# A change to a kernel

A Trainium2 kernel in Tile. Each change is traced through the code before it is run; then its result is given, and at the end why.

## The inputs

From the reference program:

~~~python
D_MODEL = 1024
BATCH = 1
SEQ = 1024
DEPTH = 1
D_FF = 2816
SSM_WIDTH = 512
SSM_GROUP = 16
SSM_GROUPS = SSM_WIDTH // SSM_GROUP
SSM_STATE = 64
DT_MIN = 1e-3
DT_MAX = 1e-1
ATT_HEADS = 8
ATT_HEAD_DIM = 64
ATT_WIDTH = ATT_HEADS * ATT_HEAD_DIM
GRID_W = 64
WIN_H = 8
WIN_W = 16
IN_COLS = SSM_WIDTH + 3 * ATT_WIDTH + 2 * D_MODEL
SPLITS = (SSM_WIDTH,
          SSM_WIDTH + ATT_WIDTH,
          SSM_WIDTH + 2 * ATT_WIDTH,
          SSM_WIDTH + 3 * ATT_WIDTH,
          SSM_WIDTH + 3 * ATT_WIDTH + D_MODEL)
EPS = 1e-6
NEG_INF = -1e30
kernel_name = "hybrid_s5_natten_macaron_encoder"
~~~

The reference program's inputs, by name, type and shape:

~~~text
x: float32 [1, 1024, 1024]
ffn1_norm: float32 [1, 1024]
ffn1_w_gate: float32 [1, 1024, 2816]
ffn1_w_up: float32 [1, 1024, 2816]
ffn1_w_down: float32 [1, 2816, 1024]
mix_norm: float32 [1, 1024]
w_in: float32 [1, 1024, 4096]
ssm_a_re_fwd: float32 [1, 32, 64]
ssm_a_im_fwd: float32 [1, 32, 64]
ssm_log_dt_fwd: float32 [1, 32]
ssm_b_re_fwd: float32 [1, 32, 64, 16]
ssm_b_im_fwd: float32 [1, 32, 64, 16]
ssm_c_re_fwd: float32 [1, 32, 16, 64]
ssm_c_im_fwd: float32 [1, 32, 16, 64]
ssm_a_re_bwd: float32 [1, 32, 64]
ssm_a_im_bwd: float32 [1, 32, 64]
ssm_log_dt_bwd: float32 [1, 32]
ssm_b_re_bwd: float32 [1, 32, 64, 16]
ssm_b_im_bwd: float32 [1, 32, 64, 16]
ssm_c_re_bwd: float32 [1, 32, 16, 64]
ssm_c_im_bwd: float32 [1, 32, 16, 64]
ssm_d: float32 [1, 512]
ssm_w_glu: float32 [1, 512, 512]
ssm_b_glu: float32 [1, 512]
att_rpb: float32 [1, 8, 15, 31]
w_branch_ssm: float32 [1, 512, 1024]
w_branch_att: float32 [1, 512, 1024]
w_out: float32 [1, 1024, 1024]
ffn2_norm: float32 [1, 1024]
ffn2_w_gate: float32 [1, 1024, 2816]
ffn2_w_up: float32 [1, 1024, 2816]
ffn2_w_down: float32 [1, 2816, 1024]
final_norm: float32 [1024]
~~~

## The kernel

This version passes the check below. Parts that the changes do not touch are left out, as marked.

~~~python
import itertools
import math
import concourse.bass as bass
import concourse.tile as tile
from concourse import mybir
F32 = mybir.dt.float32
F32R = mybir.dt.float32r
I32 = mybir.dt.int32
AF = mybir.ActivationFunctionType
ALU = mybir.AluOpType
PSUM = bass.MemoryType.PSUM
DRAM = bass.MemoryType.DRAM
P = 128
# ... lines 14 to 20 stand in the diff
NVEC = 40
WHOLE = slice(0, HALF)
NG = 32
NB = 16
RL = 240
PACE, LEAD = 6, (40, 110)
GELU = (12, 8)
FILL = (36, 6, 6)
# ... lines 29 to 60 stand in the diff
                nc.vector.tensor_tensor(
# ... lines 62 to 71 stand in the diff
class Body:
    def __init__(self, nc, tc, a, out):
        self.nc, self.tc, self.a, self.out = nc, tc, a, out
    def mm(self, out, lhsT, rhs, start=True, stop=True):
        self.nc.tensor.matmul(out, lhsT, rhs, start=start, stop=stop)
    def bank(self, name="ps"):
        return self.psum.tile([P, HALF], F32, tag="ps", name=name, bufs=8)
    def pair(self, dt, name, pool=None, tag="b"):
        pool = pool or self.big
        return [pool.tile([P, HALF], dt, tag=tag, name=f"{name}{i}") for i in (0, 1)]
    def square_add(self, st, h, eng=None):
        nc, n = self.nc, h.shape[1]
        if "acc" not in st:
            st["acc"] = self.const.tile([P, HALF], F32, tag="acc", name="acc", bufs=2)
            nc.scalar.activation(out=st["acc"][:, :n], in_=h, func=AF.Square)
        else:
            sq = self.const.tile([P, HALF], F32, tag="sq", name="sq", bufs=2)
            nc.scalar.activation(out=sq[:, :n], in_=h, func=AF.Square)
            acc = st["acc"][:, :n]
            (eng or nc.gpsimd).tensor_tensor(out=acc, in0=acc, in1=sq[:, :n], op=ALU.add)
# ... lines 92 to 99 left out
    def rstd(self, st, half, then=None, n=HALF, keep=True):
        nc = self.nc
        ps, m = self.bank(), n // P
        for t in range(m):
            self.mm(ps[:, 2 * t : 2 * t + 2], st["acc"][:, t * P : t * P + P], self.ones[:, 0:2])
        new = lambda x: self.const.tile([P, 8], F32, tag=x, name=x, bufs=2)
        y = self.rt[half] = new("rt")
        self.rsqrt(y[:, : 2 * m], ps[:, : 2 * m], new("rtt")[:, : 2 * m], new("rtm")[:, : 2 * m])
        diag = self.const.tile([P, HALF], F32, tag="sq", name="diag", bufs=2)
        for t in range(m):
            nc.vector.tensor_scalar(
                out=diag[:, t * P : t * P + P], in0=self.ident, scalar1=y[:, 2 * t : 2 * t + 1], scalar2=float(NT),
                op0=ALU.mult, op1=ALU.mult,
            )
        def spread():
            ps = self.bank()
            self.mm(ps[:, :n], self.ones, diag[:, :n])
            if keep:
                self.rs[half] = self.const.tile([P, HALF], F32, tag="rs", name="rs", bufs=2)
                nc.scalar.copy(self.rs[half][:, :n], ps[:, :n])
            if then:
                then(self.rs[half] if keep else ps)
# ... lines 122 to 128 stand in the diff
        nc.scalar.activation(out=hi, in_=h[k][half], func=AF.Copy, scale=g)
        nc.vector.scalar_tensor_tensor(
            out=lo, in0=h[k][half], scalar=g, in1=hi.bitcast(F32), op0=ALU.mult, op1=ALU.subtract
        )
        u[0][k][half], u[1][k][half] = hi, lo
    def new_u(self):
        return [[None, None] for _ in range(KD)], [[None, None] for _ in range(KD)]
    def defer(self, n, fn):
        self.later.append([n, fn])
    def poke(self):
        for item in list(self.later):
            item[0] -= 1
            if item[0] <= 0:
                self.later.remove(item)
                item[1]()
    def split(self, hi, lo, x):
        self.nc.scalar.copy(hi, x)
        self.nc.vector.tensor_tensor(out=lo, in0=x, in1=hi.bitcast(F32), op=ALU.subtract)
    def normed(self, h, gcol, u, place):
        sts = [{}, {}]
# ... lines 149 to 163 stand in the diff
        wh, wl = w
        n = len(ks)
        for part, xs in ((wh, (xh, xl)), (wl, (xh,))):
            for i, k in enumerate(ks):
                for j, x in enumerate(xs):
                    for half in halves:
                        st = first and part is wh and i == 0 and j == 0
                        sp = last and part is wl and i == n - 1
                        self.mm(banks[half], part[:, cols(i)], x[k][half], st, sp)
                        yield
# ... lines 174 to 287 stand in the diff
        nc.sync.dma_start(out=raw, in_=self.a["ssm_p"])
        are, aim, ldt = raw[:, 0, :], raw[:, 1, :], raw[:, 2, :]
        count = [0]
        def new():
            count[0] += 1
            return pool.tile([P, NG], F32, tag="sp", name=f"sp{count[0]}", bufs=14)
        def tt(x, y, op, out=None):
            out = new() if out is None else out
            nc.vector.tensor_tensor(out=out, in0=x, in1=y, op=op)
            return out
        def ts(x, s1, op0, s2=None, op1=None, out=None):
# ... lines 299 to 385 left out
        tt(mag, cs, ALU.mult, out=L[:, 0, 1, :])
        tt(mag, sn, ALU.mult, out=L[:, 1, 1, :])
# ... lines 388 to 393 left out
        tt(den, t, ALU.add, out=den)
# ... lines 395 to 398 left out
        tt(u, v, ALU.add, out=u)
        tt(u, t, ALU.mult, out=self.f[:, 0, :])
        tt(ni, are, ALU.mult, out=u)
        tt(nr, aim, ALU.mult, out=v)
        tt(u, v, ALU.subtract, out=u)
        tt(u, t, ALU.mult, out=self.f[:, 1, :])
        yield
        self.rho = keep.tile([P, NG], F32, name="rho")
        tt(mag, mag, ALU.mult, out=mag)
        tt(mag, mag, ALU.mult, out=mag)
        tt(mag, mag, ALU.mult, out=self.rho)
# ... lines 410 to 425 left out
    def ssm_k0(self, q):
# ... lines 427 to 440 left out
        ps = self.bank()[:, :P]
# ... lines 442 to 448 left out
        src = bass.AP(tensor=self.k0s.tensor, offset=self.k0s.offset + q * P * P, ap=[[16 * P + 16, 8], [P, 16], [1, 16]])
# ... lines 450 to 467 left out
        nc, pool, st = self.nc, self.ssm, {}
# ... lines 469 to 487 left out
        lo = pool.tile([P, 2, 2, 8, 16], F32, tag="lo", name="lo", bufs=4)
# ... lines 489 to 501 left out
        st.update(pad=pad, le=le, lo=lo)
        self.ss[b] = st
    def ssm_table(self, b):
        nc, pool, st = self.nc, self.ssm, self.ss[b]
        m = lambda o, x, y, op: nc.vector.tensor_tensor(out=o, in0=x, in1=y, op=op)
        if b % 2 == 0:
# ... lines 508 to 511 left out
            for i in range(7):
                n = 1 << i
                turn = lambda c: self.rot[:, i, c, g4].unsqueeze(2).to_broadcast([P, 4, n])
                old, new = tab[:, :, :, 0:n], tab[:, :, :, n : 2 * n]
# ... lines 516 to 523 left out
        nc, pool, st = self.nc, self.ssm, self.ss[b]
        ps = self.bank()
# ... lines 526 to 532 left out
        ps = self.bank()[0:32, 0 : 2 * P]
# ... lines 534 to 547 left out
    def ssm_loads(self, b):
        nc, pool, st = self.nc, self.ssm, self.ss[b]
# ... lines 550 to 552 left out
        for g in (0, 1):
            src = bass.AP(
# ... lines 555 to 558 left out
        nc, pool, st = self.nc, self.ssm, self.ss[b]
        ps = self.bank().rearrange("p (c g j) -> p c g j", c=2, g=2)
# ... lines 561 to 578 left out
    def ssm_scan(self, b):
        nc, pool, st = self.nc, self.ssm, self.ss[b]
# ... lines 581 to 600 left out
        s2, x2 = f(s), f(ta)
# ... lines 602 to 605 left out
        nc, pool, st = self.nc, self.ssm, self.ss.pop(b)
        ps = self.bank()[:, 0 : 2 * P]
# ... lines 608 to 670 left out
    def ssm_inputs(self, u, pool, side):
        nc, W = self.nc, self.W
        col = lambda i: slice(i * P, i * P + P)
        view = lambda x: x.rearrange("p (c s r) -> p c s r", c=4, s=8)
        waiting = []
        def leave(c, banks):
            z = pool.tile([P, NT], F32, tag="z", name="z", bufs=2)
            zv = z.rearrange("p (s r c) -> p c s r", s=8, r=16)
            for half in (0, 1):
                src, rs = view(banks[half]), view(self.rs[half])
# ... lines 681 to 690 left out
        for c in range(4):
            w = W.next()
            banks = {}
# ... lines 694 to 697 left out
            waiting.append((c, banks))
            if c:
                while self.later:
                    self.poke()
                while waiting:
                    leave(*waiting.pop(0))
            side()
    def gates(self, u):
        nc, W = self.nc, self.W
        for c in range(16):
            w = W.next()
            banks = [self.bank(), self.bank()]
# ... lines 710 to 714 left out
    def values(self, u, V):
        nc, W = self.nc, self.W
        for half in (0, 1):
            banks = [self.bank() for _ in range(4)]
            for q in range(4):
                wh, wl = W.next()
# ... lines 721 to 734 left out
    def heads(self, u):
        nc, W = self.nc, self.W
        box = {}
        def queries_keys(hp, own, stage):
            got = []
            for which in (0, 1):
                w = W.next()
                banks = [self.bank(), self.bank()]
# ... lines 743 to 749 left out
                place = (self.big, "b", None) if own else (self.mix, "qk", 8)
                new = lambda: place[0].tile([P, HALF], F32R, tag=place[1], name="qk", bufs=place[2])
                hi, lo = ([new(), new()] for _ in (0, 1))
                scale = 1.0 if which else -0.125
                for half in (0, 1):
                    t = stage.tile([P, HALF], F32, tag="st", name="qt", bufs=4)
# ... lines 756 to 763 left out
    def attend(self, V, queries_keys, box, y, s, at):
        nc, pool = self.nc, self.mix
        bm = self.bm
        def fill(n):
            for _ in range(n):
                if next(filler, "end") == "end" and not jobs and not loaded:
                    next(ahead, None)
# ... lines 771 to 785 left out
        def soften(h, c, ps):
# ... lines 787 to 789 left out
            f0 = P if c == 0 else 0
# ... lines 791 to 836 left out
        items = [(hp, c) for hp in range(4) for c in range(8)]
        jobs = [(y, self.sd, i, half, 0.5) for i in range(4) for half in (0, 1)]
        jobs += [(at, self.ya, i, half, 1.0) for i in range(3) for half in (0, 1)]
        stage, loaded = {}, []
        end = len(items)
        held, ending = [], iter(())
# ... lines 843 to 845 left out
        ahead = self.merge_ahead(at)
# ... lines 847 to 875 left out
    def bias(self, h):
        nc, pool = self.nc, self.pre
        raw = pool.tile([P, 384], F32, tag="raw", name="raw", bufs=1)
        src = self.a["rpb"][h]
# ... lines 880 to 893 left out
    def gelu(self):
        nc = self.nc
        view = lambda x: x.rearrange("p (t r c) -> p c t r", t=4, r=16)
        ys, fs, qs = {}, {}, {}
        ys[0] = self.ssm_outputs(0)
        yield
        for n in range(9):
            i, j = n // 2, n % 2
            if n < 8:
                if j == 0:
                    if i < 3:
                        ys[i + 1] = self.ssm_outputs(i + 1)
                    fs[i] = [self.tmp.tile([P, HALF], F32, tag="yf", name="yf", bufs=4) for _ in (0, 1)]
# ... lines 907 to 926 left out
    def glu(self, y, held):
        nc, W = self.nc, self.W
        for d in range(4):
            w = W.next()
            banks = [self.bank(), self.bank()]
# ... lines 932 to 938 left out
        for d, half, _ in held:
# ... lines 940 to 955 left out
        for i, (d, half, g) in enumerate(held):
# ... lines 957 to 963 left out
        t = pool.tile([P, HALF], F32, tag="st", name="ft", bufs=4)
# ... lines 965 to 967 left out
        (out, _, i, half, scale), t = got
        nc = self.nc
        hi, lo = (self.big.tile([P, HALF], F32R, tag="b", name="fp") for _ in (0, 1))
# ... lines 971 to 975 left out
    def merge_ahead(self, a):
        W = self.W
        ahead, ba = self.ahead = [W.next(), W.next(1)], {}
        for d in (0, 1):
            banks = [self.bank(), self.bank()]
            col = lambda i: slice((4 + i) * P, (5 + i) * P)
            yield from self.passes(banks, ahead[d], col, *a, range(3), (0, 1), True, False)
            for half in (0, 1):
                ba[d, half] = banks[half]
    def merge(self, s, a):
        nc, W = self.nc, self.W
        mh, ml, g, bs, ended = [], [], {}, {}, []
        def load():
            if loads:
# ... lines 990 to 996 stand in the diff
                    nc.sync.dma_start(out=t, in_=self.gs[8 * i + d, :, hs(half)])
        def scaled(u):
            for i in (0, 1):
                t = g[u[0], i, u[1]]
                nc.vector.tensor_tensor(out=t, in0=t, in1=self.rs[u[1]], op=ALU.mult)
        def sigmoid(u):
# ... lines 1003 to 1005 left out
        def product(x, w, o, half, ks=range(4), ps=None):
            banks = {half: ps or self.bank()}
            col = lambda i: slice((o + ks[i]) * P, (o + ks[i]) * P + P)
            self.run(self.passes(banks, w, col, *x, ks, (half,), 0 in ks, 3 in ks))
            return banks[half]
        loads = [(d, half) for d in range(KD) for half in (0, 1)]
        ready = []
        for _ in range(5):
            load()
        for _ in range(4):
            scaled(ready[0])
            sigmoid(ready.pop(0))
        ahead, ba = self.ahead
        for d in (0, 1):
            for half in (0, 1):
                bs[d, half] = product(s, ahead[d], 0, half)
# ... lines 1022 to 1028 stand in the diff
                ps = bs.pop((d, half)) if d < 2 else product(s, w, 0, half)
                nc.vector.tensor_tensor(out=x, in0=x, in1=ps, op=ALU.mult)
                ps = product(a, w, 4, half, (3,), ba.pop((d, half))) if d < 2 else product(a, w, 4, half)
                nc.vector.tensor_tensor(out=y, in0=y, in1=ps, op=ALU.mult)
                nc.gpsimd.tensor_tensor(out=x, in0=x, in1=y, op=ALU.add)
                while ended:
                    self.split(*ended.pop(0))
                ended.append((hi[half], lo[half], x))
# ... lines 1037 to 1045 left out
    def project(self, m, h, done):
        nc, W = self.nc, self.W
        for half in (0, 1):
            for d in range(KD):
                w = W.next()
                ps = {half: self.bank()}
                self.run(self.passes(ps, w, lambda i: slice(i * P, i * P + P), *m, range(KD), (half,)))
                self.poke()
                nc.vector.tensor_tensor(out=h[d][half], in0=h[d][half], in1=ps[half], op=ALU.add)
                done(d, half)
    def build(self):
# ... lines 1057 to 1060 left out
        ) as psum, tc.manual_schedule():
            self.const, self.big, self.psum = const, big, psum
            self.later, self.rs, self.rt = [], {}, {}
            self.W = W = Weights(nc, wp)
            scratch = lambda name, shape: dram.tile(shape, F32, name=name)
            self.zs = scratch("zs", [NB, P, 2, P])
            self.ys = scratch("ys", [4 * P, NT])
            self.rows = scratch("rows", [NG, 16, RL])
            self.k0s = scratch("k0s", [4, P, P])
            self.gs = scratch("gs", [16, P, NT])
# ... lines 1071 to 1079 stand in the diff
            for k in range(KD):
                nc.sync.dma_start(out=h[k][0], in_=a["x"][k][:, hs(0)])
                if k < 2:
                    W.load(k + 1)
            for k in range(KD):
                nc.sync.dma_start(out=h[k][1], in_=a["x"][k][:, hs(1)])
            self.ident = const.tile([P, P], F32, name="ident")
            nc.sync.dma_start(out=self.ident, in_=a["ident"])
            self.ones = const.tile([P, P], F32, name="ones")
            nc.vector.memset(self.ones, 1.0 / NT)
            self.eps = const.tile([P, 1], F32, name="eps")
# ... lines 1091 to 1114 stand in the diff
                    self.ssm_inputs(um, sp, lambda: (next(g, None), next(g, None), next(g, None)))
                    self.run(g)
                with pool("ssm") as self.ssm:
                    self.ss = {}
                    g = self.ssm_steps()
                    V = []
                    rest = itertools.chain(self.gates(um), self.values(um, V))
                    for n, _ in enumerate(rest):
                        if n % PACE == 0 and not LEAD[0] < n < LEAD[1] and next(g, "end") == "end":
                            break
                    self.run(g)
            yp, s, at = (([[None, None] for _ in range(4)], [[None, None] for _ in range(4)]) for _ in (0, 1, 2))
            with pool("pre") as self.pre:
# ... lines 1128 to 1130 left out
                with pool("glu") as self.tmp:
                    queries_keys, box = self.heads(um)
                    g = self.gelu()
                    next(g)
                    self.bias(0)
                    self.bias(1)
                    rest = itertools.chain(rest, queries_keys(0, True, self.tmp))
                    for n, _ in enumerate(rest):
                        if n > GELU[0] and n % GELU[1] == 0:
                            next(g, None)
                    self.run(g)
# ... lines 1142 to 1154 stand in the diff
                def finish(at, rs):
                    half, sl = spans[at]
                    n = sl.stop - sl.start
                    for k in range(KD):
                        t = h[k][half][:, sl]
                        if at == last:
                            nc.vector.scalar_tensor_tensor(
                                out=t, in0=t, scalar=self.vecs[:, GF + k : GF + k + 1], in1=rs[:, :n],
                                op0=ALU.mult, op1=ALU.mult,
                            )
                        else:
                            nc.gpsimd.tensor_tensor(out=t, in0=t, in1=rs[:, :n], op=ALU.mult)
                        o = half * HALF
                        eng = nc.scalar if at == last and k % 2 else nc.sync
                        eng.dma_start(out=self.out[k][:, o + sl.start : o + sl.stop], in_=t)
                def done2(d, half, sl):
                    t, at = h[d][half][:, sl], spans.index((half, sl))
                    self.square_add(sts[at], t, nc.vector if at else nc.gpsimd)
                    if at < last:
                        nc.scalar.activation(out=t, in_=t, func=AF.Copy, scale=self.vecs[:, GF + d : GF + d + 1])
# ... lines 1175 to 1181 stand in the diff
    import numpy as np
    f = {k: np.asarray(v) for k, v in inputs.items()}
    c = np.ascontiguousarray
    def tiles(w, n=P):
        k, m = w.shape
        return c(w.reshape(k // P, P, m // n, n).transpose(2, 1, 0, 3).reshape(m // n, P, k // P * n))
    a = {}
    x = f["x"][0].reshape(16, 64, 1024).transpose(2, 1, 0)
    a["x"] = c(x.reshape(KD, P, NT))
# ... lines 1191 to 1197 stand in the diff
    a["w_glu"] = tiles(f["ssm_w_glu"][0])
    a["w_br"] = c(np.concatenate([tiles(f["w_branch_ssm"][0]), tiles(f["w_branch_att"][0])], axis=2))
    a["w_out"] = tiles(f["w_out"][0])
    col = lambda v: v.reshape(-1, P).T
    a["vecs"] = c(
        np.concatenate(
            [col(f[n]) for n in ("ffn1_norm", "mix_norm", "ffn2_norm", "final_norm", "ssm_d", "ssm_b_glu")], axis=1
# ... lines 1205 to 1226 left out
def program(nc, arrays):
    a = {
        n: nc.dram_tensor(f"in_{n}", v.shape, mybir.dt.from_np(v.dtype), kind="ExternalInput").ap()
        for n, v in arrays.items()
    }
    out = nc.dram_tensor("out", (KD, P, NT), F32, kind="ExternalOutput").ap()
    with tile.TileContext(nc) as tc:
        Body(nc, tc, a, out).build()
def kernel(**inputs):
    import numpy as np
# ... lines 1237 to 1243 stand in the diff
    return np.ascontiguousarray(y)
~~~

## The check

Each version is built for the chip and then run in the instruction-level simulator with its race detector on. The run must end, and the outputs must be finite and agree with the reference within bounds. A version can fail by a data race, a semaphore race, a deadlock, NaN or inf, wrong values, a read of memory that it has not written, or a refusal by the build. The simulator fills memory that was never written with NaN and refuses most reads of bytes that still belong to an earlier tile. Tile gives a tile its slot at its first write; tiles of one tag take their slots in the order in which the code first writes them, while other ready work may be reordered; a deadlock over slots is found when the kernel is built.

## Change 1, to the kernel above

~~~diff
--- before.py
+++ after.py
@@ -14,7 +14,7 @@
 KD = 8
 NT = 1024
 HALF = 512
-BLOCKS = [2, 2, 3, 3, 3, 3, 3, 3]
+NF = 22
 EPS = 1e-6
 BIG = 1e30
 G1, GM, G2, GF, DS, BG = 0, 8, 16, 24, 32, 36
@@ -29,32 +29,61 @@
 FETCH, RATE, GLU, LATE = 16, (0, 4, 4, 2), 23, 29
 def hs(half):
     return slice(half * HALF, half * HALF + HALF)
+RAWS, PARTS = 4, 8
+FILLED, ACT, TAIL = 7, 26, 3
+FIRST = (1, 2, 6, 7, 5, 4, 3)
+THEN = (1, 6, 2, 7, 5, 4, 3)
 class Weights:
     def __init__(self, nc, pool):
         self.nc, self.pool = nc, pool
-        self.units, self.loaded, self.split, self.at = [], 0, 0, 0
-        self.raw, self.parts = {}, {}
+        self.raws, self.loaded, self.live = [], 0, 0
+        self.units, self.split, self.at = [], 0, 0
+        self.tiles, self.parts, self.pairs = {}, {}, {}
     def plan(self, src):
-        self.units.append(src)
+        self.units.append(("u", len(self.raws)))
+        self.raws.append(src)
+    def plan_pairs(self, pairs, order):
+        for p, q in order:
+            if p not in self.pairs:
+                self.pairs[p] = {"raw": len(self.raws)}
+                self.raws.extend(pairs[p])
+            self.units.append(("p", p, q))
     def load(self, upto):
-        while self.loaded < min(upto, len(self.units)):
-            src = self.units[self.loaded]
+        while self.loaded < min(upto, len(self.raws)) and self.live < RAWS:
+            src = self.raws[self.loaded]
             n = src.shape[1]
-            raw = self.pool.tile([P, 1024], F32, tag="wr", name="wr", bufs=3)
-            if len(src.shape) == 3:
-                n *= src.shape[2]
-                self.nc.sync.dma_start(out=raw[:, :n].rearrange("p (d c) -> p d c", d=src.shape[1]), in_=src)
-            else:
-                self.nc.sync.dma_start(out=raw[:, :n], in_=src)
-            self.raw[self.loaded] = (raw, n)
+            raw = self.pool.tile([P, 1024], F32, tag="wr", name="wr", bufs=RAWS)
+            self.nc.sync.dma_start(out=raw[:, :n], in_=src)
+            self.tiles[self.loaded] = raw
             self.loaded += 1
-    def prepare(self, upto):
-        nc = self.nc
-        while self.split < min(upto, len(self.units)):
-            self.load(self.split + 1)
-            raw, n = self.raw.pop(self.split)
-            hi = self.pool.tile([P, 1024], F32R, tag="wh", name="wh", bufs=4)
-            lo = self.pool.tile([P, 1024], F32R, tag="wl", name="wl", bufs=4)
+            self.live += 1
+    def drop(self, i):
+        del self.tiles[i]
+        self.live -= 1
+    def blocks(self, p):
+        st = self.pairs[p]
+        if "S" in st:
+            return
+        i = st["raw"]
+        self.load(i + 2)
+        x, y = self.tiles[i], self.tiles[i + 1]
+        a11, a12, a21, a22 = x[:, :HALF], x[:, HALF:], y[:, :HALF], y[:, HALF:]
+        s1, s2, s4 = (self.spool.tile([P, HALF], F32, tag="ws4", name="ws", bufs=6) for _ in range(3))
+        m = lambda o, u, v, op: self.nc.gpsimd.tensor_tensor(out=o, in0=u, in1=v, op=op)
+        m(s1, a21, a22, ALU.add)
+        m(s2, s1, a11, ALU.subtract)
+        m(a21, a11, a21, ALU.subtract)
+        m(s4, a12, s2, ALU.subtract)
+        st["S"] = {1: a11, 6: s2, 2: a12, 7: a21, 5: s1, 4: a22, 3: s4}
+        st["left"] = {0: {1, 2}, 1: {4, 7}}
+    def prepare_one(self):
+        nc, u = self.nc, self.units[self.split]
+        if u[0] == "u":
+            i = u[1]
+            self.load(i + 1)
+            raw = self.tiles[i]
+            n = self.raws[i].shape[1]
+            hi, lo = (self.pool.tile([P, 1024], F32R, tag="wp", name="wp", bufs=PARTS) for _ in (0, 1))
             cuts = [0, P, n] if self.split < 2 else [0, n]
             for a, b in zip(cuts, cuts[1:]):
                 nc.scalar.copy(hi[:, a:b], raw[:, a:b])
@@ -62,10 +91,41 @@
                     out=lo[:, a:b], in0=raw[:, a:b], in1=hi[:, a:b].bitcast(F32), op=ALU.subtract
                 )
             self.parts[self.split] = (hi, lo)
-            self.split += 1
-            self.load(self.split + 3)
+            self.drop(i)
+        else:
+            p, q = u[1:]
+            self.blocks(p)
+            st = self.pairs[p]
+            src = st["S"][q]
+            t = self.pool.tile([P, 1024], F32R, tag="wp", name="wp", bufs=PARTS)
+            hi, lo = t[:, :HALF], t[:, HALF:]
+            nc.scalar.copy(hi, src)
+            nc.vector.tensor_tensor(out=lo, in0=src, in1=hi.bitcast(F32), op=ALU.subtract)
+            self.parts[self.split] = (hi, lo)
+            for i, left in st["left"].items():
+                if q in left:
+                    left.remove(q)
+                    if not left:
+                        self.drop(st["raw"] + i)
+        self.split += 1
+        self.load(len(self.raws))
+        if u[0] == "p":
+            for v in self.units[self.split : self.split + 3]:
+                if v[0] == "p" and self.loaded >= self.pairs[v[1]]["raw"] + 2:
+                    self.blocks(v[1])
+    def cost(self, i):
+        return 2 if self.units[i][0] == "u" else 1
+    def prepare(self, upto):
+        while self.split < min(upto, len(self.units)):
+            self.prepare_one()
+    def fill(self, parts):
+        while self.split < len(self.units):
+            if sum(self.cost(i) for i in range(self.at - 1, self.split + 1)) > parts:
+                break
+            self.prepare_one()
     def next(self, ahead=2):
-        self.prepare(self.at + 1 + ahead)
+        if ahead is not None:
+            self.prepare(self.at + 1 + ahead)
         got = self.parts.pop(self.at)
         self.at += 1
         return got
@@ -122,7 +182,7 @@
         self.defer(1, spread)
     def enter(self, h, k, half, gcol, u, pool, tag):
         nc = self.nc
-        n = 16 if tag == "act" else None
+        n = ACT if tag == "act" else None
         hi = pool.tile([P, HALF], F32R, tag=tag, name="uh", bufs=n)
         lo = pool.tile([P, HALF], F32R, tag=tag, name="ul", bufs=n)
         g = self.vecs[:, gcol + k : gcol + k + 1]
@@ -149,15 +209,11 @@
         def parts(d, half):
             self.enter(h, d, half, gcol, u, *place[half])
         def done(d, half):
-            if half == 0 and d:
-                parts(d - 1, 0)
+            if d:
+                parts(d - 1, half)
             self.square_add(sts[half], h[d][half])
             if d == KD - 1:
-                if half == 0:
-                    parts(d, 0)
-                else:
-                    for k in range(KD):
-                        parts(k, 1)
+                parts(d, half)
                 self.defer(2, lambda: self.rstd(sts[half], half))
         return done
     def passes(self, banks, w, cols, xh, xl, ks, halves=(0, 1), first=True, last=True):
@@ -174,114 +230,204 @@
     def run(self, gen):
         for _ in gen:
             pass
-    def plan_ffn(self, W, wg, wu, wd):
-        f0, pend = 0, []
-        for n in BLOCKS:
-            for i in range(n):
-                W.plan(wg[f0 + i])
-                W.plan(wu[f0 + i])
-                if i == (f0 == BLOCKS[0]):
-                    for src in pend:
-                        W.plan(src)
-            cols = slice(f0 * 256, (f0 + n) * 256)
-            pend = [wd[d][:, cols] for d in range(4)] if n > 1 else [wd[:, :, cols].rearrange("d p c -> p d c")]
-            f0 += n
-        for src in pend:
-            W.plan(src)
-    def ffn(self, h, uh, ul, done, spans, fresh=False):
+    def plan_ffn(self, W, name, wg, wu, wd, plain):
+        for f in range(plain):
+            W.plan(wg[f])
+            W.plan(wu[f])
+        fs = range(plain, NF)
+        order = [((name, f), q) for q in FIRST for f in fs[:2]] + [((name, f), q) for f in fs[2:] for q in THEN]
+        W.plan_pairs({(name, f): (wu[f], wg[f]) for f in fs}, order)
+        for half in (0, 1):
+            for f in range(NF):
+                W.plan(wd[f])
+    def scale(self, x, k, half, gcol, rs):
+        t = x[k][half]
+        self.nc.vector.scalar_tensor_tensor(
+            out=t, in0=t, scalar=self.vecs[:, gcol + k : gcol + k + 1], in1=rs, op0=ALU.mult, op1=ALU.mult
+        )
+    def combine(self, x):
+        nc, T = self.nc, {}
+        self.T = T
+        m = lambda o, u, v, op: nc.gpsimd.tensor_tensor(out=o, in0=u, in1=v, op=op)
+        b11, b12, b21, b22 = ([x[4 * i + j][n] for j in range(4)] for i, n in ((0, 0), (0, 1), (1, 0), (1, 1)))
+        f = {}
+        def parts(q, src, big):
+            T[q] = ([], [])
+            for j in range(4):
+                pool, tag, n = (self.big, "b", None) if j < big else (self.tmp, "act", ACT)
+                hi, lo = (pool.tile([P, HALF], F32R, tag=tag, name="tq", bufs=n) for _ in (0, 1))
+                self.split(hi, lo, src[j])
+                T[q][0].append(hi)
+                T[q][1].append(lo)
+        def ahead():
+            f[3], f[2] = ([self.tmp.tile([P, HALF], F32, tag="act", name="tf", bufs=ACT) for _ in range(4)] for _ in (0, 1))
+            for j in range(4):
+                m(f[3][j], b22[j], b12[j], ALU.subtract)
+                m(f[2][j], f[3][j], b11[j], ALU.add)
+        def diff(o, u, v):
+            for j in range(4):
+                m(o[j], u[j], v[j], ALU.subtract)
+        return {
+            "B11": lambda: parts(1, b11, 0),
+            "B21": lambda: parts(2, b21, 4),
+            "ahead": ahead,
+            "T2": lambda: parts(6, f[2], 4),
+            "T3": lambda: parts(7, f[3], 4),
+            "t1": lambda: diff(b12, b12, b11),
+            "T1": lambda: parts(5, b12, 4),
+            "t4": lambda: diff(f[2], b21, f[2]),
+            "T4": lambda: parts(4, f[2], 4),
+            "B22": lambda: parts(3, b22, 2),
+        }
+    def spill(self, f, half, a):
+        self.nc.sync.dma_start(out=self.act[f, half], in_=a)
+    def gate_up_plain(self, f, uh, ul, after):
+        W = self.W
+        col = lambda i: slice(i * P, i * P + P)
+        wg, wu = W.next(1), W.next(1)
+        got = []
+        for half in (0, 1):
+            g, u = {half: self.bank()}, {half: self.bank()}
+            for k in range(KD):
+                for banks, w in ((g, wg), (u, wu)):
+                    self.run(self.passes(banks, w, lambda i: col(k), uh, ul, [k], (half,), k == 0, k == KD - 1))
+                after(half * KD + k)
+            got.append((f, g[half], u[half], half))
+        return got
+    def evac_plain(self, f, gate, up, half):
+        nc = self.nc
+        sg, a = (self.tmp.tile([P, HALF], F32, tag="act", name=n, bufs=ACT) for n in ("sg", "a"))
+        nc.vector.tensor_tensor(out=sg, in0=gate, in1=self.rs[half], op=ALU.mult)
+        nc.scalar.activation(out=sg, in_=sg, func=AF.Silu)
+        nc.vector.tensor_tensor(out=a, in0=up, in1=self.rs[half], op=ALU.mult)
+        nc.vector.tensor_tensor(out=a, in0=a, in1=sg, op=ALU.mult)
+        self.spill(f, half, a)
+    def gate_up(self, plain, after):
         nc, W = self.nc, self.W
-        tile_f = {}
-        col = lambda i: slice(i * P, i * P + P)
-        def evac(f, gate, up, half):
-            sg = self.tmp.tile([P, HALF], F32, tag="t1", name="sg", bufs=2)
-            a = self.tmp.tile([P, HALF], F32, tag="t2", name="a", bufs=2)
-            nc.vector.tensor_tensor(out=sg, in0=gate, in1=self.rs[half], op=ALU.mult)
-            nc.scalar.activation(out=sg, in_=sg, func=AF.Silu)
-            nc.vector.tensor_tensor(out=a, in0=up, in1=self.rs[half], op=ALU.mult)
-            nc.vector.tensor_tensor(out=a, in0=a, in1=sg, op=ALU.mult)
-            self.split(tile_f[f][0][half], tile_f[f][1][half], a)
-        held, ended = [], []
-        def settle():
-            while held:
-                evac(*held.pop(0))
-        def gate_up(f):
-            tile_f[f] = (self.pair(F32R, "ah"), self.pair(F32R, "al"))
-            wg = W.next()
-            wu = W.next() if f == 0 and fresh else None
-            for halves in ((0,), (1,)) if f < 1 + fresh else ((0, 1),):
-                g = {half: self.bank() for half in halves}
-                u = None
-                if wu and halves == (0,):
-                    u = {0: self.bank()}
-                    for k in range(KD):
-                        for banks, w in ((g, wg), (u, wu)):
-                            self.run(self.passes(banks, w, lambda i: col(k), uh, ul, [k], halves, k == 0, k == KD - 1))
-                else:
-                    self.run(self.passes(g, wg, col, uh, ul, range(KD), halves))
+        fs = range(plain, NF)
+        order = [(f, q) for q in FIRST for f in fs[:2]] + [(f, q) for f in fs[2:] for q in THEN]
+        st = {f: {} for f in fs}
+        bank_of = {1: "a", 2: "a", 6: "b", 7: "b", 4: "b", 5: "c", 3: "c"}
+        add = lambda o, u, v: nc.vector.tensor_tensor(out=o, in0=u, in1=v, op=ALU.add)
+        new = lambda n: self.tmp.tile([P, HALF], F32, tag="act", name=n, bufs=ACT)
+        for n, (f, q) in enumerate(order):
+            s = st[f]
+            wh, wl = W.next(None)
+            first = q in (1, 6, 5)
+            if first:
+                s[bank_of[q]] = self.bank()
+            ps = s[bank_of[q]]
+            xh, xl = self.T[q]
+            for j in range(4):
+                c = slice(j * P, j * P + P)
+                self.mm(ps, wh[:, c], xh[j], first and j == 0, False)
+                self.mm(ps, wh[:, c], xl[j], False, False)
+            for j in range(4):
+                c = slice(j * P, j * P + P)
+                self.mm(ps, wl[:, c], xh[j], False, j == 3)
+            if q == 1:
+                s["t"] = new("t")
+                nc.scalar.copy(s["t"], ps)
+            elif q == 6:
+                s["u"] = new("u")
+                add(s["u"], s["t"], ps)
+            elif q == 7:
+                s["v"] = new("v")
+                add(s["v"], s["t"], ps)
+            elif q == 5:
+                add(s["v"], s["v"], ps)
+                nc.scalar.activation(out=s["v"], in_=s["v"], func=AF.Silu)
+            elif q == 4:
+                add(s["t"], s["t"], ps)
+                nc.scalar.activation(out=s["t"], in_=s["t"], func=AF.Silu)
+            elif q == 3:
+                add(s["u"], s["u"], ps)
+                nc.vector.tensor_tensor(out=s["u"], in0=s["u"], in1=s["v"], op=ALU.mult)
+                nc.vector.tensor_tensor(out=s["t"], in0=s["t"], in1=s["a"], op=ALU.mult)
+                self.spill(f, 0, s["t"])
+                self.spill(f, 1, s["u"])
+                st[f] = None
+            after(n)
+            W.fill(FILLED)
+    def feed(self, steps, plain, late):
+        self.early = {}
+        rest = {2: ("T3", "t1"), 5: ("T1", "t4"), 7: ("T4",), 9: ("B22",)}
+        def after(n):
+            if n in late:
+                late[n]()
+            for x in rest.get(n, ()):
+                steps[x]()
+            self.poke()
+            if n == 7 * (NF - plain) - 3:
+                for f in range(2):
+                    t = self.early[f] = self.tmp.tile([P, HALF], F32, tag="act", name="ar", bufs=ACT)
+                    self.nc.sync.dma_start(out=t, in_=self.act[f, 0])
+        self.gate_up(plain, after)
+    def feed_down(self, h, src, done, spans):
+        for half in (0, 1):
+            for k in range(KD):
+                self.nc.sync.dma_start(out=h[k][half], in_=src[k][:, hs(half)])
+        raw, parts = self.early, {}
+        for half in (0, 1):
+            raw, parts = self.down(half, h, done, spans[half], raw, parts)
+    def down(self, half, h, done, spans, raw, parts):
+        nc, W = self.nc, self.W
+        banks = [self.bank() for _ in range(KD)]
+        def load(f, half, raw, parts):
+            if f < NF and f not in raw and f not in parts:
+                raw[f] = self.tmp.tile([P, HALF], F32, tag="act", name="ar", bufs=ACT)
+                nc.sync.dma_start(out=raw[f], in_=self.act[f, half])
+        def split(f, raw, parts):
+            if f < NF and f not in parts:
+                hi, lo = (self.tmp.tile([P, HALF], F32R, tag="act", name="ap", bufs=ACT) for _ in (0, 1))
+                self.split(hi, lo, raw.pop(f))
+                parts[f] = (hi, lo)
+        def product(f, d, w, sl, first, last):
+            (wh, wl), (xh, xl) = w, parts[f]
+            c = slice(d * P, d * P + P)
+            o = banks[d][:, sl]
+            self.mm(o, wh[:, c], xh[:, sl], first, False)
+            self.mm(o, wh[:, c], xl[:, sl], False, False)
+            self.mm(o, wl[:, c], xh[:, sl], False, last)
+        for f in range(3):
+            load(f, half, raw, parts)
+        split(0, raw, parts)
+        split(1, raw, parts)
+        for f in range(NF - TAIL):
+            w = W.next()
+            for d in range(KD):
+                product(f, d, w, WHOLE, f == 0, False)
+            parts[f] = None
+            load(f + 3, half, raw, parts)
+            split(f + 2, raw, parts)
+            self.poke()
+        units = [W.next(1) for _ in range(TAIL)]
+        after = ({}, {})
+        for f in range(NF - TAIL, NF):
+            split(f, raw, parts)
+        if half == 0:
+            for f in range(3):
+                load(f, 1, *after)
+        ended = []
+        for at, sl in enumerate(spans):
+            for d in range(KD):
+                for i, f in enumerate(range(NF - TAIL, NF)):
+                    product(f, d, units[i], sl, False, i == TAIL - 1)
+                t = h[d][half][:, sl]
+                nc.vector.scalar_tensor_tensor(
+                    out=t, in0=banks[d][:, sl], scalar=0.5, in1=t, op0=ALU.mult, op1=ALU.add
+                )
+                while ended:
+                    done(*ended.pop(0))
+                ended.append((d, half, sl))
+                if half == 0 and d in (3, 5):
+                    split(d // 4, *after)
+                if at == len(spans) - 1 and d == KD - 1:
+                    W.prepare(W.at + 2)
                 self.poke()
-                if f == 1 and halves == (1,):
-                    settle()
-                wu = wu or W.next()
-                if not u:
-                    u = {half: self.bank() for half in halves}
-                    self.run(self.passes(u, wu, col, uh, ul, range(KD), halves))
-                self.poke()
-                held.extend((f, g[half], u[half], half) for half in halves)
-            if f == 0 and not fresh:
-                while self.later:
-                    self.poke()
-            if f or not fresh:
-                settle()
-        def last_down(f0, n):
-            units = []
-            for at, (half, sl) in enumerate(spans):
-                xh, xl = ([{half: tile_f[f0 + i][j][half][:, sl]} for i in range(n)] for j in (0, 1))
-                for dp in range(4):
-                    if at == 0:
-                        units.append(W.next(min(2, 3 - dp)))
-                    while ended:
-                        done(*ended.pop(0))
-                    parts = (range(n - 1), range(n - 1, n)) if at == dp == 0 else (range(n),)
-                    banks = [self.bank()[:, : sl.stop - sl.start] for _ in (0, 1)]
-                    for ks in parts:
-                        for d in (0, 1):
-                            c = lambda i: slice(ks[i] * 256 + d * P, ks[i] * 256 + d * P + P)
-                            self.run(self.passes({half: banks[d]}, units[dp], c, xh, xl, ks, (half,), 0 in ks, n - 1 in ks))
-                    for d in (0, 1):
-                        ps = banks[d]
-                        t = h[2 * dp + d][half][:, sl]
-                        nc.vector.scalar_tensor_tensor(out=t, in0=ps, scalar=0.5, in1=t, op0=ALU.mult, op1=ALU.add)
-                        ended.append((2 * dp + d, half, sl))
-                    if at == len(spans) - 1:
-                        W.prepare(W.at + dp + 1)
-                    self.poke()
-            while ended:
-                done(*ended.pop(0))
-        def down(f0, n):
-            xh = [tile_f[f0 + i][0] for i in range(n)]
-            xl = [tile_f[f0 + i][1] for i in range(n)]
-            for dp in range(4):
-                w = W.next() if n > 1 or dp == 0 else w
-                o = 0 if n > 1 else dp * 256
-                for d in (0, 1):
-                    banks = [self.bank(), self.bank()]
-                    c = lambda i: slice(o + i * 256 + d * P, o + i * 256 + d * P + P)
-                    self.run(self.passes(banks, w, c, xh, xl, range(n)))
-                    for half in (0, 1):
-                        t = h[2 * dp + d][half]
-                        nc.vector.scalar_tensor_tensor(
-                            out=t, in0=banks[half], scalar=0.5, in1=t, op0=ALU.mult, op1=ALU.add
-                        )
-                self.poke()
-        f0, prev = 0, None
-        for n in BLOCKS:
-            for i in range(n):
-                gate_up(f0 + i)
-                if i == (f0 == BLOCKS[0]) and prev:
-                    down(*prev)
-            prev = (f0, n)
-            f0 += n
-        last_down(*prev)
+        while ended:
+            done(*ended.pop(0))
+        return after
     def ssm_params(self, pool, keep):
         nc = self.nc
         raw = pool.tile([P, 3, NG], F32, name="sraw")
@@ -990,7 +1136,7 @@
                 d, half = loads.pop(0)
                 ready.append((d, half))
                 for i in (0, 1):
-                    t = self.tmp.tile([P, HALF], F32, tag="gl", name="gl", bufs=6) if d else self.big.tile(
+                    t = self.tmp.tile([P, HALF], F32, tag="act", name="gl", bufs=ACT) if d else self.big.tile(
                         [P, HALF], F32, tag="b", name="gl"
                     )
                     g[d, i, half] = t
@@ -1022,7 +1168,7 @@
         W.prepare(W.at + 2)
         for d in range(KD):
             w = ahead.pop(0) if ahead else W.next()
-            pool, tag, n = (self.big, "b", None) if d < 4 else (self.tmp, "act", 16)
+            pool, tag, n = (self.big, "b", None) if d < 4 else (self.tmp, "act", ACT)
             hi, lo = ([pool.tile([P, HALF], F32R, tag=tag, name="m", bufs=n) for _ in (0, 1)] for _ in (0, 1))
             for half in (0, 1):
                 x, y = g.pop((d, 0, half)), g.pop((d, 1, half))
@@ -1071,9 +1217,11 @@
             self.ya = scratch("ya", [4, P, NT])
             self.sd = scratch("sd", [4, P, NT])
             self.hd = scratch("hd", [KD, P, NT])
-            self.plan_ffn(W, a["wg1"], a["wu1"], a["wd1"])
+            self.act = scratch("act", [NF, 2, P, HALF])
+            self.hm = scratch("hm", [KD, P, NT])
+            self.plan_ffn(W, 1, a["wg1"], a["wu1"], a["wd1"], 2)
             self.plan_mix(W)
-            self.plan_ffn(W, a["wg2"], a["wu2"], a["wd2"])
+            self.plan_ffn(W, 2, a["wg2"], a["wu2"], a["wd2"], 0)
             h = [self.pair(F32, "h") for _ in range(KD)]
             self.vecs = const.tile([P, NVEC], F32, name="vecs")
             nc.sync.dma_start(out=self.vecs, in_=a["vecs"])
@@ -1091,24 +1239,52 @@
             nc.vector.memset(self.eps, EPS)
             um = self.new_u()
             with pool("ffn1", 2) as self.tmp:
+                W.spool = self.tmp
                 u = self.new_u()
-                place = ((self.tmp, "act"), (big, "b"))
+                sts = [{}, {}]
                 for half in (0, 1):
                     for k in range(KD):
-                        self.enter(h, k, half, G1, u, *place[half])
+                        self.enter(h, k, half, G1, u, big, "b")
                         if half == 0 and k < 2:
                             W.prepare(k + 1)
+                        self.square_add(sts[half], h[k][half], nc.gpsimd if k % 2 else nc.vector)
                 W.prepare(3)
-                for half in (0, 1):
-                    st = {}
-                    for k in range(KD):
-                        self.square_add(st, h[k][half], nc.vector if k % 3 else nc.gpsimd)
-                    self.defer(6, lambda st=st, half=half: self.rstd(st, half))
-                mix_done = self.normed(h, GM, um, ((big, "b"), (big, "b")))
+                held = []
+                def after0(n):
+                    if n == KD + 3:
+                        self.rstd(sts[0], 0)
+                    if n == KD + 5:
+                        self.poke()
+                held = self.gate_up_plain(0, *u, after0)
+                self.evac_plain(*held.pop(0))
+                for k in range(KD):
+                    self.scale(h, k, 0, G1, self.rs[0])
+                steps = self.combine(h)
+                def after1(n):
+                    if n == 2:
+                        self.rstd(sts[1], 1)
+                    if n == 4:
+                        self.poke()
+                        self.evac_plain(*held.pop(0))
+                        steps["B11"]()
+                        for j in range(4):
+                            self.scale(h, j, 1, G1, self.rs[1])
+                            self.scale(h, j + 4, 1, G1, self.rs[1])
+                        steps["ahead"]()
+                    if n == KD - 1:
+                        steps["B21"]()
+                held += self.gate_up_plain(1, *u, after1)
+                del u
+                W.fill(FILLED)
+                steps["T2"]()
+                self.evac_plain(*held.pop(0))
+                self.evac_plain(*held.pop(0))
+                self.feed(steps, 2, {})
+                mix_done = self.normed(h2 := [self.pair(F32, "h") for _ in range(KD)], GM, um, ((big, "b"), (big, "b")))
                 def done1(d, half, sl):
                     mix_done(d, half)
-                    nc.sync.dma_start(out=self.hd[d][:, hs(half)], in_=h[d][half])
-                self.ffn(h, *u, done1, [(0, WHOLE), (1, WHOLE)], True)
+                    nc.sync.dma_start(out=self.hd[d][:, hs(half)], in_=h2[d][half])
+                self.feed_down(h2, a["x"], done1, [[WHOLE], [WHOLE]])
             with pool("keep") as keep:
                 with pool("sp") as sp:
                     g = self.ssm_params(sp, keep)
@@ -1142,13 +1318,34 @@
                 with pool("mix") as self.mix:
                     self.attend(V, queries_keys, box, yp, s, at)
             with pool("ffn2", 2) as self.tmp:
+                W.spool = self.tmp
                 m = self.merge(s, at)
-                h = [self.pair(F32, "h2") for _ in range(KD)]
+                x = [self.pair(F32, "h2") for _ in range(KD)]
                 for half in (0, 1):
                     for k in range(KD):
-                        nc.sync.dma_start(out=h[k][half], in_=self.hd[k][:, hs(half)])
-                u = self.new_u()
-                self.project(m, h, self.normed(h, G2, u, ((big, "b"), (self.tmp, "act"))))
+                        nc.sync.dma_start(out=x[k][half], in_=self.hd[k][:, hs(half)])
+                sums = [{}, {}]
+                steps = self.combine(x)
+                def entered(d, half):
+                    self.square_add(sums[half], x[d][half])
+                    nc.sync.dma_start(out=self.hm[d][:, hs(half)], in_=x[d][half])
+                    if d == KD - 1:
+                        self.defer(2 - half, lambda: self.rstd(sums[half], half, (first, second)[half], HALF, False))
+                def first(rs):
+                    for k in range(KD):
+                        self.scale(x, k, 0, G2, rs)
+                    steps["B11"]()
+                    steps["B21"]()
+                def second(rs):
+                    for j in range(4):
+                        self.scale(x, j, 1, G2, rs)
+                        self.scale(x, j + 4, 1, G2, rs)
+                    steps["ahead"]()
+                    steps["T2"]()
+                self.project(m, x, entered)
+                del m
+                self.feed(steps, 0, {})
+                h = [self.pair(F32, "h3") for _ in range(KD)]
                 spans = [(0, WHOLE), (1, slice(0, 256)), (1, slice(256, HALF))]
                 sts = [{} for _ in spans]
                 last = len(spans) - 1
@@ -1175,7 +1372,7 @@
                     if d == KD - 1:
                         then = lambda rs: finish(at, rs)
                         self.defer(2, lambda: self.rstd(sts[at], half, then, sl.stop - sl.start, at < last))
-                self.ffn(h, *u, done2, spans)
+                self.feed_down(h, self.hm, done2, [[WHOLE], [sl for _, sl in spans[1:]]])
                 while self.later:
                     self.poke()
 def layout(inputs):
@@ -1191,7 +1388,7 @@
     for i in (1, 2):
         a[f"wg{i}"] = tiles(f[f"ffn{i}_w_gate"][0])
         a[f"wu{i}"] = tiles(f[f"ffn{i}_w_up"][0])
-        a[f"wd{i}"] = tiles(f[f"ffn{i}_w_down"][0], 256)
+        a[f"wd{i}"] = c(f[f"ffn{i}_w_down"][0].reshape(NF, P, 1024))
     w_in = f["w_in"][0]
     a["w_in"] = tiles(w_in)
     a["w_v"] = c(w_in[:, 1536:2048].reshape(4, 2, P, 512).transpose(0, 2, 1, 3).reshape(4, P, 1024))
@@ -1237,7 +1434,7 @@
     import concourse.bacc as bacc
     from concourse.bass_utils import run_bass_kernel_spmd
     arrays = layout(inputs)
-    nc = bacc.Bacc("TRN2", target_bir_lowering=False, num_devices=1)
+    nc = bacc.Bacc("TRN2", target_bir_lowering=False, num_devices=1, dynamic_dma_scratch_size=1024)
     program(nc, arrays)
     r = run_bass_kernel_spmd(nc, [{f"in_{n}": v for n, v in arrays.items()}], core_ids=[0])
     y = np.asarray(r.results[0]["out"]).reshape(1024, 64, 16).transpose(2, 1, 0).reshape(1, 1024, 1024)
~~~

### Trace

1. Hunks in order.
 - `BLOCKS` goes and `NF = 22` comes.
 - `Weights` gets tags `wr` (4 slots), `wp` (8), `ws4` (6), plus Winograd pair units.
 - `enter` uses `ACT` = 26 slots of tag `act`.
 - `normed.done` enters both halves one step late.
 - The FFN becomes `combine`, `gate_up_plain`, `gate_up`, `feed`, `feed_down` and `down`, with DRAM scratch `act` and `hm`.
 - `merge` moves `gl` and `m` to tag `act`.
 - `build` rewires both FFNs; `wd` gets a new layout; the DMA scratch shrinks to 1024.

2. Is the algebra right? In `blocks`, x is `wu` and y is `wg`, so a11, a12 are up and a21, a22 are gate. s1=a21+a22, s2=s1-a11, a21 becomes a11-a21, s4=a12-s2. In `combine`, f3=b22-b12, f2=f3+b11, b12 becomes b12-b11, and `t4` gives b21-f2.
 - Bank a: P1+P2, up half 0.
 - Bank b: P6, then +P7, then +P4 with its sign folded in; t plus this is gate half 0.
 - Bank c: P5, then +P3; v plus P5 is gate half 1, and u = P1+P6 plus c is up half 1.

 All four blocks agree with Winograd's form, and the spills are (f,0)=t and (f,1)=u.

3. Are the accumulations started properly? `first = q in (1, 6, 5)` sets start at j=0 only; q=2, 7, 4, 3 continue in the same bank without start. No other group opens in that bank, so the bits stay set, and a synchronized read in mid-group is allowed according to the Trainium skill's PSUM page. Each `add` has one PSUM input.

4. Is each T present before its product? First order: n=0,1 is q1; 2,3 q2; 4,5 q6; 6,7 q7; 8,9 q5; 10,11 q4; 12,13 q3. `rest` makes T3 after n=2, T1 after 5, T4 after 7, B22 after 9. For FFN2, `defer(2 - half, ...)` with half=1 fires `rstd` in after(0) and `spread` in after(1), which runs `second` and T2. T2 precedes n=4, and f3 exists before T3 at n=2. Closed by those counts.

5. Weight raws: after units 0, 1, 2 the live raws are 3,4,5,6. Unit 3 drops raw 3 and loads 7. Unit 4 calls `blocks` on raws 4,5, then the lookahead takes 6,7, filling six `ws4` slots. Unit 6 drops raw 4, unit 7 drops 6, unit 14 drops 5, unit 15 drops 7. At unit 15 the next pair is at raws 8,9, loaded; two s4 tiles remain plus three new, 5 of 6. The last pair drops its raws likewise and `wd` raws follow.

6. `wp`: `fill(7)` counts the current unit, so at most 7 tiles. In `down`, three units use 6. The tail holds units 19, 20, 21 and `next(1)` makes 22: exactly 8. The final `W.prepare(W.at + 2)` follows the last products. No overrun.

7. Big tag in FFN1: h 16 + u 32 = 48. B21 is made at n=7 of plain f=1, after the 16 u tiles of half 0 have their last use. Later: h 16, B21 8, T2 8, T3 8 = 40; `t1` ends b11 (36); T1 ends at 40; `t4` ends b21 (36); T4 44; B22 reaches 47 and falls to 44. The pool's size is in left-out lines. Tag `act`: 8 + 8 + 2 at first, 18 after u, v and B22; merge needs at most 6 + 16 = 22. All are below 26.

8. SBUF: W 48 KiB, FFN pool 52 + 12 KiB, const about 13.4 KiB: 128384 bytes. With 48 big tiles, 98304 more: 226688 against 229376 - 1024 = 228352, if the scratch argument is bytes per partition. The big size is unprinted, so the total stays conditional.

9. DRAM `act`: written by `spill`, read in `feed` at n=137 in FFN1 (n=151 in FFN2) and in `load`; the names agree. `wd` reshaped to [f, P, 1024] gives rows of f and output column d*P, which `product` slices. `x` is reloaded from `a["x"]` and from `hm`, stored before scaling.

10. PSUM in `down`: `banks = [self.bank() for _ in range(KD)]`, and tag `ps` has `bufs=8` of one 2 KiB bank each, all of PSUM. At f=0 the loop writes all eight with start; their last access is the tail's `scalar_tensor_tensor` after f=21. Can anything ask for a ninth between?
 - Half 0: `later` is empty on entry to `down`, so its pokes do nothing.
 - End of half 0: `while ended: done(*ended.pop(0))` calls `done(7, 0, ...)`, which runs `self.defer(2, lambda: self.rstd(sts[half], half))`. No poke follows before half 1.
 - Half 1, f=0: eight banks take their first write, poke lowers the count to 1.
 - Half 1, f=1: eight products, poke lowers it to 0 and calls `rstd`, whose `ps, m = self.bank(), n // P` is a ninth tile, first written by `self.mm(ps[:, 2 * t ...` on TensorE.

11. Who frees a slot for it? Only banks[0] after f=21 and its evacuation, and those matmuls stand behind the `rstd` matmul in code. The whole body is inside `tc.manual_schedule()`. If that keeps TensorE in code order, the matmul waits for a slot which only later TensorE work frees: a cycle. If the scheduler may put ready products in front, `rstd` waits till the tail and all ends well, since rs[0] is read only after `down`. What `manual_schedule` permits is unprinted. The hand interleaving by `poke`, `defer` and pacing constants points to code order.

12. Does the removed code show the difference? Old `last_down` took two banks per step and released them at once, so its pokes had free banks. In FFN2, `done2` for span 0 defers 2 in the same way and meets the same ninth bank. For its span 1, the `rstd` comes after d=1 of span 2, when banks 0 and 1 are evacuated; that one has room.

13. Weighing: the algebra, order, weight slots and SBUF counts hold. The one unclosed demand is the ninth PSUM bank at f=1 of half 1 in FFN1's `down`, certain under code order and harmless under free reordering. The forecast is a slot deadlock, found at build, with real doubt over the scheduling mode.

Verdict before the run: it deadlocks (chance of passing: 42 in 100).

### Result

The version deadlocked.

~~~text
DeadlockException: Deadlock detected!
Tile ps_4385 (needed by I-4386, InstMatmult from kernel.py::136) is waiting for a slot of tag 'ps' (without tag= or offset=, a tile's tag is its name) of pool 'psum' (bufs=8); all of that tag's slots are held by ps_4305, ps_4306, ps_4307, ps_4308, ps_4309, ps_4310, ps_4311, ps_4312.
Tile wr_4408 (needed by I-4409, InstDMACopy from kernel.py::56) is waiting for a slot of tag 'wr' (without tag= or offset=, a tile's tag is its name) of pool 'w' (bufs=4); all of that tag's slots are held by wr_4136, wr_4291, wr_4317, wr_4353.
If the tiles on a line above must be live at the same time, raise bufs= for their tag or give some of them another tag.
  line 1438, in kernel: program(nc, arrays)
  line 1430, in program: with tile.TileContext(nc) as tc:
~~~

## Trying a fix

Steps 10 and 11 found this: `ps_4385`, needed by I-4386, is the deferred `rstd` bank, while `ps_4305` to `ps_4312` are the eight `banks` of `down`. The waiting `wr_4408` is likely a consequence. A repair can empty `later` before half 1 opens its banks.

~~~diff
--- before.py
+++ after.py
@@ -370,4 +370,6 @@
         raw, parts = self.early, {}
         for half in (0, 1):
+            while self.later:
+                self.poke()
             raw, parts = self.down(half, h, done, spans[half], raw, parts)
     def down(self, half, h, done, spans, raw, parts):
~~~

After half 0 all eight banks are evacuated, so `rstd` and `spread` find slots and release them before half 1 writes its own eight. The loop covers both FFNs; in the second FFN the last two spans have banks 0 and 1 free by then. The tags `acc`, `rs` and `sq` keep two slots, and their older users are finished. What remains is FFN2's order and the error bounds, neither yet tested. Chance of passing: 71 in 100.

The patched version stopped with an error in the simulator.

~~~text
RuntimeError: I-696: start=False matmul into ps_657 outside an open accumulation group in that PSUM bank (none started, already stopped, or the data belongs to another group): missing start=True?
~~~

### A second try, on top of the first

The first fault is gone: the build completes, and another fault that it hid shows in the simulator. In `gate_up`, `self.mm(ps, wl[:, c], xh[j], False, j == 3)` stops the group after every q, while `first = q in (1, 6, 5)` opens none for q 2, 7, 4 and 3. Counting from `ps_657`, two q=1 products with their `t` tiles and copies take 30 numbers and three filled units take 9, so I-696 is the first q=2 matmul into the stopped bank. Step 3 checked starts, not stops. `down` repeats the slip: a span's tail stops a bank that the next span still adds to. Delaying the stops would leave reads inside open groups, so each product should be a complete group with its sums in SBUF, and `down` should finish its banks before evacuating any.

~~~diff
--- before.py
+++ after.py
@@ -308,5 +308,4 @@
         order = [(f, q) for q in FIRST for f in fs[:2]] + [(f, q) for f in fs[2:] for q in THEN]
         st = {f: {} for f in fs}
-        bank_of = {1: "a", 2: "a", 6: "b", 7: "b", 4: "b", 5: "c", 3: "c"}
         add = lambda o, u, v: nc.vector.tensor_tensor(out=o, in0=u, in1=v, op=ALU.add)
         new = lambda n: self.tmp.tile([P, HALF], F32, tag="act", name=n, bufs=ACT)
@@ -314,12 +313,9 @@
             s = st[f]
             wh, wl = W.next(None)
-            first = q in (1, 6, 5)
-            if first:
-                s[bank_of[q]] = self.bank()
-            ps = s[bank_of[q]]
+            ps = self.bank()
             xh, xl = self.T[q]
             for j in range(4):
                 c = slice(j * P, j * P + P)
-                self.mm(ps, wh[:, c], xh[j], first and j == 0, False)
+                self.mm(ps, wh[:, c], xh[j], j == 0, False)
                 self.mm(ps, wh[:, c], xl[j], False, False)
             for j in range(4):
@@ -329,4 +325,7 @@
                 s["t"] = new("t")
                 nc.scalar.copy(s["t"], ps)
+            elif q == 2:
+                s["a"] = new("pa")
+                add(s["a"], s["t"], ps)
             elif q == 6:
                 s["u"] = new("u")
@@ -334,6 +333,8 @@
             elif q == 7:
                 s["v"] = new("v")
-                add(s["v"], s["t"], ps)
+                add(s["v"], s["u"], ps)
+                add(s["t"], s["u"], ps)
             elif q == 5:
+                add(s["u"], s["u"], ps)
                 add(s["v"], s["v"], ps)
                 nc.scalar.activation(out=s["v"], in_=s["v"], func=AF.Silu)
@@ -414,6 +415,7 @@
         for at, sl in enumerate(spans):
             for d in range(KD):
-                for i, f in enumerate(range(NF - TAIL, NF)):
-                    product(f, d, units[i], sl, False, i == TAIL - 1)
+                if at == 0:
+                    for i, f in enumerate(range(NF - TAIL, NF)):
+                        product(f, d, units[i], WHOLE, False, i == TAIL - 1)
                 t = h[d][half][:, sl]
                 nc.vector.scalar_tensor_tensor(
~~~

Every `gate_up` bank now starts and stops once before its reads. The sums remain P1+P2, P1+P6+P7+P4, P1+P6+P7+P5 and P1+P6+P5+P3. One more `act` tile per f brings the first pair to about 20 of 26. In `down` all tails stop on the first span, and later spans only read; banks 0 and 1 are free again when the deferred `rstd` asks. Accuracy and later phases are still unrun, which is the main doubt. Chance of passing: 70 in 100.

The patched version passed the check.

The run confirms both cures for the check: `later` is emptied before `down` opens its banks, and every product in `gate_up` is a complete group. The run was not on a chip. The `down` hunk and the order of FFN2 were not tested alone. No run showed that the check refuses the stops of `down`, where the two spans write different columns of a bank, or that it refuses a read inside an open group. The patch finishes each bank of `down` before that bank's own first evacuation, not all banks before any evacuation. The patch gives up the PSUM sums across products for more `act` tiles and VectorE adds, and in FFN2 the last span's tail products no longer follow the first span's evacuation.

## Why change 1 failed

A slot of tag `ps` is free only after its tile's last use, and inside `tc.manual_schedule()`, where each engine keeps code order, a wait for it must not rest on later work of the same engine. The message shows the held slots, and the build shows that ready products did not overtake `rstd`. Before the change, `last_down` took two banks per step and evacuated them at once, so a deferred `rstd` found room.

The second run gives another rule: to pass the simulator, a matmul that `mm` issues with start=False must fall inside a group that is still open in its bank. It comes from the simulator's message. The change stopped the group after each q and then added q 2, 7, 4 and 3 to it. The old FFN code passed one start and one stop through `passes` for each bank. By the Trainium skill's page on PSUM, the stop flag has no observable effect and the bits stay set, so on hardware those products would still have been added. For this second fault the patch satisfies the check; it does not correct a sum.

On a chip. The build stops while the instructions are being ordered, so no program exists and nothing reaches a chip.

The trace in hindsight. The forecast of a slot deadlock was right, and steps 10 and 11 decided it. Recounted and holding: weight slots 8 of 8, the big-tag peak of 48 in step 7, n=137 in step 9.

Step 11 left open whether products may overtake `rstd`; the result settles that they did not. Step 8 rested on the unprinted big pool; the patched version leaves the pools alone and passed, which fits. Step 12's second place, FFN2 after span 0, has the same shape; the patched version drains `later` there too, and no run showed that place failing alone.

Step 1 says that `merge` moves `m` to tag `act`; the diff shows that `m` had that tag already and that only its slot count changes, from 16 to `ACT`.

Step 3 argued from the has_written bits and the starts, and did not ask what a stop does to the simulator's account of a group. The run after the first try showed that the continued groups are refused. Step 13 called the ninth bank the one unclosed demand, so it missed this fault, which the deadlock hid.

To carry over. When a change makes a loop hold every slot of a PSUM tag, count the deferred callbacks that can fire inside it, including those queued by the previous call's last step. Check that each finds a slot not waiting on later work of the same engine. Then follow each bank's stops as well as its starts: to pass the simulator, a start=False matmul that `mm` issues may come after a stop on the same partitions of its bank only when a start=True matmul has opened a new group in between.
